# A change to a kernel

A Trainium2 kernel in raw Bass. Each change is traced through the code before it is run; then its result is given, and at the end why.

## The inputs

From the reference program:

~~~python
D_MODEL = 1024
BATCH = 1
SEQ = 512
DEPTH = 1
HEAD_DIM = 64
SB_HEADS = 8
SA_HEADS = 8
SA_KV_HEADS = 2
IDX_HEADS = 8
IDX_DIM = 32
TOPK_MAX = 256
Q_BLOCK = 128
D_FF = 4 * D_MODEL
EPS = 1e-6
SB_W = SB_HEADS * HEAD_DIM
SA_QW = SA_HEADS * HEAD_DIM
SA_KVW = SA_KV_HEADS * HEAD_DIM
IDX_QW = IDX_HEADS * IDX_DIM
SPLIT_SIZES = (SB_W, SB_W, SB_W, SA_QW, SA_KVW, SA_KVW, IDX_QW, IDX_DIM, IDX_HEADS, D_MODEL, D_MODEL)
PROJ_W = SB_W * 3 + SA_QW + 2 * SA_KVW + IDX_QW + IDX_DIM + IDX_HEADS + 2 * D_MODEL
kernel_name = "hybrid_stickbreak_dsa_gated_block"
_drawn_inputs = setup_inputs
def setup_inputs(seed: int = 0) -> dict:
    key = jax.random.key(seed)
    ks = jax.random.split(key, 16)
    L = DEPTH
    def nrm(k, shape, fan_in):
        return jax.random.normal(k, shape, jnp.float32) * (fan_in ** -0.5)
    def gain(k, shape):
        return 1.0 + 0.02 * jax.random.normal(k, shape, jnp.float32)
    return {
        "x": jax.random.normal(ks[0], (BATCH, SEQ, D_MODEL), jnp.float32),
        "norm_mix": gain(ks[1], (L, D_MODEL)),
        "w_in": nrm(ks[2], (L, D_MODEL, PROJ_W), D_MODEL),
        "q_norm_sb": gain(ks[3], (L, HEAD_DIM)),
        "k_norm_sb": gain(ks[4], (L, HEAD_DIM)),
        "q_norm_sa": gain(ks[5], (L, HEAD_DIM)),
        "k_norm_sa": gain(ks[6], (L, HEAD_DIM)),
        "w_branch_sb": nrm(ks[7], (L, SB_W, D_MODEL), SB_W),
        "w_branch_sa": nrm(ks[8], (L, SA_QW, D_MODEL), SA_QW),
        "w_out": nrm(ks[9], (L, D_MODEL, D_MODEL), D_MODEL),
        "norm_mlp": gain(ks[10], (L, D_MODEL)),
        "w_ff1": nrm(ks[11], (L, D_MODEL, D_FF), D_MODEL),
        "w_ff2": nrm(ks[12], (L, D_FF, D_MODEL), D_FF),
    }
def setup_inputs(seed=0):
    import zlib
    import numpy as np
    out = dict(_drawn_inputs(seed))
    spreads = {}
    factors = {'q_norm_sb': 8.0, 'k_norm_sb': 8.0, 'q_norm_sa': 8.0, 'k_norm_sa': 8.0, 'norm_mlp': 3.367}
    for name, (base, spread) in spreads.items():
        noise = np.random.default_rng([zlib.crc32(name.encode()), seed]).standard_normal(out[name].shape)
        drawn = base * np.exp(spread * noise) if base else spread * noise
        out[name] = __import__('jax').numpy.asarray(drawn.astype(out[name].dtype))
    for name, factor in factors.items():
        out[name] = (out[name] * factor).astype(out[name].dtype)
    return out
~~~

## The kernel

This version passes the check below. Parts that the changes do not touch are left out, as marked.

~~~python
from contextlib import ExitStack
import concourse.bass as bass
from concourse import mybir
ALU = mybir.AluOpType
ACT = mybir.ActivationFunctionType
AX = mybir.AxisListType
F32 = mybir.dt.float32
F32R = mybir.dt.float32r
I32 = mybir.dt.int32
BF16 = mybir.dt.bfloat16
P = 128
S = 512
D = 1024
FF = 4 * D
TB = S // P
KD = D // P
HD = 64
# ... lines 18 to 25 left out
C_QSB, C_KSB, C_VSB, C_QSA, C_KVI = 0, 512, 1024, 1536, 2048
C_KW = 2560
C_GATE = 2600
RAW, CUT, SLAB = 4, 2, 2048
GROUPS = [C_KVI, C_QSB, C_KSB, C_QSA, C_VSB]
KVI, QSB, KSB, QSA, VSB = range(5)
SL_PROJ = 0
SL_GATE = SL_PROJ + 2 * len(GROUPS)
# ... lines 34 to 41 stand in the diff
def block_kernel(nc, x, norm_mix, w_in, q_norm_sb, k_norm_sb, q_norm_sa, k_norm_sa,
                 w_branch_sb, w_branch_sa, w_out, norm_mlp, w_ff1, w_ff2, out):
    ctx = ExitStack()
    with ctx:
        def sb(name, shape, dt, where=ctx):
            return where.enter_context(nc.sbuf_tensor(name, shape, dt))
        def sem(name):
            return ctx.enter_context(nc.semaphore(name))
# ... lines 50 to 60 left out
        b_hi = sb("b_hi", [P, KD, S], F32R, late)
        b_lo = sb("b_lo", [P, KD, S], F32R, late)
        cut3_hi = sb("cut3_hi", [P, SLAB], F32R, late)
        cut3_lo = sb("cut3_lo", [P, SLAB], F32R, late)
        late.close()
        sb("under_attention_and_mlp", [P, 24, S], F32)
        cut_hi = sb("cut_hi", [P, CUT, SLAB], F32R)
        cut_lo = sb("cut_lo", [P, CUT, SLAB], F32R)
        a_hi = sb("a_hi", [P, KD, S], F32R)
        a_lo = sb("a_lo", [P, KD, S], F32R)
        raw = sb("raw", [P, RAW, SLAB], F32)
        stacks = ExitStack()
        sb("below_k_stack", [P, 5, S], F32, stacks)
        k_stack = sb("k_stack", [P, S], F32R, stacks)
# ... lines 75 to 80 stand in the diff
        oT_sb = qo_sb[:, 0::2, :]
        qT_sa = sb("qT_sa", [P, 4, S], F32)
        ident = sb("ident", [P, P], F32)
        const_f = sb("const_f", [P, 3, P], F32)
# ... lines 85 to 105 left out
        def slot(j, n=1):
            return gates[:, j:j + n, :].rearrange("p a b -> p (a b)")
        x_tok = gates[:, 0:8, :].rearrange("p (m a) b -> p m (a b)", m=TB)
        xres = x_tok
        SQ = 8
# ... lines 111 to 117 stand in the diff
        q_parts = [t[:, 0:2 * S].rearrange("p (a b) -> p a b", a=2) for t in (sp_hi, sp_lo)]
        k_parts = [slot(3).bitcast(F32R), slot(4).bitcast(F32R)]
        q_in, k_in = gates[:, 8:16, :], slot(5)
        kw_raw = lg[:, 0, 0:320].rearrange("p (k c) -> p k c", k=KD)
        gain_rows = lg[0:20, 0, 384:512]
        kw_hi, kw_lo = (t[:, 0:320].rearrange("p (k c) -> p k c", k=KD) for t in (sp_hi, sp_lo))
        rel = [lg_flat[:, j * S:(j + 1) * S] for j in range(2)]
# ... lines 125 to 132 left out
        def bank(j, a=0, b=S):
            return ps[:, j * S + a:j * S + b]
# ... lines 135 to 138 left out
        raw_in = [sem(f"raw_in{j}") for j in range(RAW)]
        hi_done = sem("hi_done")
        lo_done = sem("lo_done")
        half_done = sem("half_done")
# ... lines 143 to 204 left out
        br_out = sem("br_out")
        mg_sum = sem("mg_sum")
        mg_hi = sem("mg_hi")
# ... lines 208 to 220 stand in the diff
        x_d = x[0]
        win, wsb, wsa, wout, wf1, wf2 = w_in[0], w_branch_sb[0], w_branch_sa[0], w_out[0], w_ff1[0], w_ff2[0]
        def slab_source(i):
            if i < SL_GATE:
                g, half = divmod(i - SL_PROJ, 2)
                return [(0, P, 4, rows(win, half * 512, 4, GROUPS[g], 512))]
            if i < SL_BR:
                return [(0, P, 8, rows(win, 0, 8, C_GATE + 256 * (i - SL_GATE), 256))]
            if i < SL_OUT:
                q = i - SL_BR
                c0 = 512 * (q // 2)
                if q % 2 == 0:
# ... lines 233 to 246 stand in the diff
        def slab_used(i):
            if i < SL_GATE:
                g, half = divmod(i - SL_PROJ, 2)
                return (proj_done, 4 * g + 4) if half or g == 0 else (half_done, g)
            if i < SL_BR:
# ... lines 252 to 294 stand in the diff
            cut = nc.vector.tensor_tensor(cut_slot(i, cut_lo, part, parts), raw[:, i % RAW, part * w:(part + 1) * w],
                                          cut_slot(i, cut_hi, part, parts).bitcast(F32), ALU.subtract)
            if part == parts - 1:
                cut.then_inc(lo_done, 1)
        def stationary_weights(i, k, nk, col, dst, rhs_hi, rhs_lo, start, stop):
            w_hi = cut_slot(i, cut_hi, k, nk)[:, col:col + P]
            w_lo = cut_slot(i, cut_lo, k, nk)[:, col:col + P]
            nc.tensor.matmul(dst, w_hi, rhs_hi, start=start, stop=False)
            nc.tensor.matmul(dst, w_hi, rhs_lo, start=False, stop=False)
            return nc.tensor.matmul(dst, w_lo, rhs_hi, start=False, stop=stop)
        def moving_weights(i, k, dst, l_hi, l_lo, start, stop):
            w_hi, w_lo = cut_slot(i, cut_hi, k, 4), cut_slot(i, cut_lo, k, 4)
            nc.tensor.matmul(dst, l_hi, w_hi, start=start, stop=False)
            nc.tensor.matmul(dst, l_hi, w_lo, start=False, stop=False)
            return nc.tensor.matmul(dst, l_lo, w_hi, start=False, stop=stop)
# ... lines 310 to 314 left out
        def _(sp):
            def load(i):
                if i >= RAW:
                    sp.wait_ge(lo_done, i - RAW + 1)
                for p0, np_, nk, src in slab_source(i):
                    dst = raw[p0:p0 + np_, i % RAW, :].rearrange("p (k c) -> p k c", k=nk)
                    sp.dma_start(dst, src).then_inc(raw_in[i % RAW], 16)
            sp.dma_start(x_tok[:, 0, :], x_d[0:P, :]).then_inc(x_in[0], 16)
            sp.dma_start(gain_rows[0:8, :], norm_mix[0].rearrange("(a b) -> a b", b=P)).then_inc(gains_in, 16)
            sp.dma_start(gain_rows[8:16, :], norm_mlp[0].rearrange("(a b) -> a b", b=P)).then_inc(gains_in, 16)
# ... lines 325 to 328 left out
            sp.dma_start(x_tok[:, 1, :], x_d[P:2 * P, :]).then_inc(x_in[1], 16)
            load(1)
            for m in range(2, TB):
                sp.dma_start(x_tok[:, m, :], x_d[m * P:(m + 1) * P, :]).then_inc(x_in[m], 16)
            sp.dma_start(kw_raw, rows(win, 0, 8, C_KW, 40)).then_inc(kw_in, 16)
            for i in range(2, 6):
                load(i)
            sp.wait_ge(kix_out, 1)
            for quad in range(4):
                p = slice(IXD * quad, IXD * quad + IXD)
                sp.dma_start(k_in[p, :], k_parts[quad % 2][0:IXD, :].bitcast(F32)).then_inc(ix_stacked, 16)
            sp.wait_ge(tr_out, 4)
            for quad in range(4):
                p = slice(IXD * quad, IXD * quad + IXD)
                for h in range(4):
                    sp.dma_start(q_in[p, h::4, :],
                                 q_parts[quad // 2][IXD * h:IXD * h + IXD, :, :].bitcast(F32)).then_inc(ix_stacked, 16)
            for i in range(6, SL_OUT + 4):
                load(i)
# ... lines 348 to 371 stand in the diff
            count = [0]
            def link(ins):
                count[0] += 1
# ... lines 375 to 418 left out
            for n in range(32):
# ... lines 420 to 423 left out
                if n % 8 == 0:
                    if b:
                        pool.wait_ge(mask_ready, b)
                    link(pool.tensor_scalar(bias, dist[:, (3 - b) * P:S], -0.5, None, ALU.mult))
                    pool.tensor_tensor(bias, bias, topmask[b], ALU.add).then_inc(bias_done, 1)
                else:
                    pool.wait_ge(bias_done, n)
                    pool.tensor_scalar(bias, sa_bias[(n - 1) % 4][:, 0:w], 2.0 ** (sa_head(n - 1) - sa_head(n)), None,
                                       ALU.mult).then_inc(bias_done, 1)
            for f in range(8):
                pool.wait_ge(br_out, 8 * (f // 4) + 4 + f % 4 + 1)
# ... lines 435 to 445 stand in the diff
            def norm_square(m, src, junk):
                A(junk, src, ACT.Square, accum_out=row_ss[:, m:m + 1]).then_inc(row_sq, 1)
            def norm_hi(u, dst):
                m, hf = divmod(u % 8, 2)
                act.wait_ge(nt_gained, u + 1)
                A(dst[:, 4 * hf:4 * hf + 4, m * P:(m + 1) * P],
                  rows_t(u).rearrange("p (a b) -> p a b", a=4), ACT.Copy).then_inc(nt_hi, 1)
            nc.scalar.preload_act_table_set("natural_log_exp_and_others")
            for m in range(TB):
# ... lines 455 to 458 left out
                if m == 0:
                    act.wait_ge(gain_t, 1)
                    A(gain[:, :], bank(7, 0, 20), ACT.Copy).then_inc(gain_ready, 1)
# ... lines 462 to 475 left out
            def square(n):
                g, m = divmod(n, TB)
                act.wait_ge(proj_done, n + 1)
                if n >= 1:
                    act.wait_ge(ss_done, n)
                w = P if g == KVI else S
                A(slot(2)[:, 0:w], bank(m, 0, w), ACT.Square).then_inc(sq_done, 1)
            def turned(n):
# ... lines 484 to 490 left out
                else:
                    dst, gj = {QSB: (q_sb, 16), KSB: (kT_sb, 17), QSA: (qT_sa, 18)}[g]
# ... lines 493 to 568 left out
            for n in range(32 + 2):
# ... lines 570 to 574 left out
                if n >= 2:
# ... lines 576 to 582 left out
                    A(pT[u % 2][:, q % 2, 0:b + 1, q % 4 // 2, :],
                      bank(2 + q % 2, 0, (b + 1) * P).rearrange("p (a b) -> p a b", b=P), ACT.Copy).then_inc(pt_out, 1)
# ... lines 585 to 595 left out
            for c in range(8):
                if c == 4:
                    act.wait_ge(osa_out, 8)
                A(b_hi[:, c, :], (oT_sb if c < 4 else qT_sa)[:, c % 4, :], ACT.Copy).then_inc(o_hi, 1)
            gate_out(15)
            gate_sigmoid(15)
            act_cut(SL_BR + 1)
            for q in range(4):
                if q < 4:
                    act_cut(SL_BR + 2 + q)
                if q % 2:
                    for j in range(4):
                        f = 4 * (q // 2) + j
                        act.wait_ge(mg_sum, f + 1)
# ... lines 610 to 616 stand in the diff
                    act.wait_ge(row_sq, TB + m)
                    norm_square(TB + m, xres[:, m, :], slot(14, 2))
# ... lines 619 to 643 stand in the diff
            def link(ins):
                count[0] += 1
                ins.then_inc(dve_self, 1)
                dve.wait_ge(dve_self, count[0])
            V = nc.vector
            dve.wait_ge(ident_done, 1)
            dve.wait_ge(const_made, 1)
            V.memset(cold_b[:, :], 0.0)
            V.tensor_copy(const_r[:, :, :], const_f[:, 0:2, :])
            V.tensor_copy(ident_b, ident[:, :])
            V.tensor_copy(mask_b, mask_f).then_inc(const_cut, 1)
            def norm_scale(m, dst, src):
                dve.wait_ge(row_ready, m + 1)
                V.tensor_scalar(dst, src, row_r[:, m:m + 1], None, ALU.mult).then_inc(row_scaled, 1)
            def norm_gain(u, g0):
# ... lines 659 to 662 left out
                V.tensor_tensor(rows_t(u).rearrange("p (a b) -> p a b", a=4),
                                bank(4 + u % 2).rearrange("p (a b) -> p a b", a=4),
                                gain[:, g0 + 4 * hf:g0 + 4 * hf + 4].unsqueeze(2).to_broadcast([P, 4, P]),
                                ALU.mult).then_inc(nt_gained, 1)
            def norm_lo(u, hi, lo):
                m, hf = divmod(u % 8, 2)
                at = (slice(None), slice(4 * hf, 4 * hf + 4), slice(m * P, (m + 1) * P))
# ... lines 670 to 853 left out
            for c in range(8):
                dve.wait_ge(o_hi, c + 1)
                V.tensor_tensor(b_lo[:, c, :], (oT_sb if c < 4 else qT_sa)[:, c % 4, :],
                                b_hi[:, c, :].bitcast(F32), ALU.subtract).then_inc(o_cut, 1)
            dve_cut(SL_BR + 1)
            for q in range(4):
                dve_cut(SL_BR + 2 + q)
                dve.wait_ge(*((gsb_ready, 8) if q % 2 == 0 else (gsa_ready, 4 * (q // 2) + 4)))
                for j in range(4):
                    f = 8 * (q % 2) + 4 * (q // 2) + j
                    dve.wait_ge(br_done, 4 * q + j + 1)
                    V.tensor_tensor(gates[:, f, :], bank(4 * (q % 2) + j), gates[:, f, :], ALU.mult).then_inc(br_out, 1)
                if q % 2:
                    for j in range(4):
                        f = 4 * (q // 2) + j
                        dve.wait_ge(mg_hi, f + 1)
                        V.tensor_tensor(a_lo[:, f, :], gates[:, f, :], a_hi[:, f, :].bitcast(F32),
                                        ALU.subtract).then_inc(mg_cut, 1)
            def add_to_x(n, m):
                part = xres[:, m, n * 512:(n + 1) * 512]
                return V.tensor_tensor(part, bank(m), part, ALU.add)
            dve_cut(SL_OUT + 2)
            for m in range(TB):
                dve.wait_ge(x2_in[m], 16)
# ... lines 878 to 884 stand in the diff
                    add_to_x(1, m).then_inc(wo_out, 1)
# ... lines 886 to 921 stand in the diff
            def norm_turn(m, src):
                pe.wait_ge(row_scaled, m + 1)
                for hf in range(2):
# ... lines 925 to 927 left out
                    for k in range(4):
                        t = T.transpose(bank(4 + u % 2, k * P, (k + 1) * P),
# ... lines 930 to 938 left out
            T.transpose(bank(7, 0, 20), gain_rows[:, :], ident[0:20, 0:20]).then_inc(gain_t, 1)
            def slab_ready(i):
                pe.wait_ge(lo_done, i + 1)
            def project_part(g, half, m, between=None):
                for k in range(4):
                    kk, t = 4 * half + k, slice(m * P, (m + 1) * P)
                    mm = moving_weights(SL_PROJ + 2 * g + half, k, bank(m), a_hi[:, kk, t], a_lo[:, kk, t],
# ... lines 946 to 949 left out
            def project(g, half, index=False):
                slab_ready(SL_PROJ + 2 * g + half)
                for m in range(TB):
# ... lines 953 to 958 left out
                    mm = project_part(g, half, m, (lambda k: index_logits(u0 + k)) if index and u0 >= 0 else None)
# ... lines 960 to 965 left out
            def turn(n):
# ... lines 967 to 989 left out
            for k in range(KD):
                T.matmul(bank(6)[0:40, :], kw_hi[:, k, :], a_hi[:, k, :], start=(k == 0), stop=False)
                T.matmul(bank(6)[0:40, :], kw_hi[:, k, :], a_lo[:, k, :], start=False, stop=False)
                mm = T.matmul(bank(6)[0:40, :], kw_lo[:, k, :], a_hi[:, k, :], start=False, stop=(k == KD - 1))
# ... lines 994 to 1097 left out
            def sa_values(u):
# ... lines 1099 to 1102 left out
                for i in range(b + 1):
                    for g in range(SAKV):
                        mm = T.matmul(bank(4 + u % 2, 0, 2 * P)[64 * g:64 * g + 64, :], v_sa[:, i, 64 * g:64 * g + 64],
# ... lines 1106 to 1122 left out
            for q in range(4):
                i = SL_BR + q
                slab_ready(i)
                for j in range(4):
# ... lines 1127 to 1130 left out
                    for k in range(4):
# ... lines 1132 to 1134 left out
                        mm = stationary_weights(i, k, 4, j * P, bank(4 * (q % 2) + j), b_hi[:, c, :], b_lo[:, c, :],
                                                start=(k == 0), stop=(k == 3))
                    mm.then_inc(br_done, 1)
            def out_part(n, half, m):
                for k in range(4):
                    kk, t = 4 * half + k, slice(m * P, (m + 1) * P)
                    if n == 0 and m == 0:
                        pe.wait_ge(mg_cut, kk + 1)
                    mm = moving_weights(SL_OUT + 2 * n + half, k, bank(m), a_hi[:, kk, t], a_lo[:, kk, t],
# ... lines 1144 to 1147 left out
            for m in range(TB):
                mm = out_part(0, 0, m)
            mm.then_inc(half_done, 1)
            slab_ready(SL_OUT + 1)
            for m in range(TB):
                out_part(0, 1, m).then_inc(wo_done, 1)
            for m in range(2):
                pe.wait_ge(wo_out, m + 1)
                out_part(1, 0, m)
            slab_ready(SL_OUT + 3)
            for m in range(TB):
                if m >= 2:
                    pe.wait_ge(wo_out, m + 1)
                    out_part(1, 0, m)
# ... lines 1162 to 1208 stand in the diff
def kernel(**inputs):
    import numpy as _np
    import concourse.bacc as _bacc
# ... lines 1212 to 1226 left out
~~~

## The check

Each version is built for the chip and then run in the instruction-level simulator with its race detector on. The run must end, and the outputs must be finite and agree with the reference within bounds. A version can fail by a data race, a semaphore race, a deadlock, NaN or inf, wrong values, a read of memory that it has not written, or a refusal by the build. The simulator fills memory that was never written with NaN and refuses most reads of bytes that still belong to an earlier tile.

## Change 1, to the kernel above

~~~diff
--- before.py
+++ after.py
@@ -34,8 +34,12 @@
 SL_BR = SL_GATE + 8
 SL_OUT = SL_BR + 4
 SL_FF = SL_OUT + 4
-FG = 4
-SL_END = SL_FF + 8 * FG
+FG = 8
+A11, S2, A12, S1, S4, S3, A22 = range(7)
+LAST = [0, 2, 1, 3, 4, 5, 6]
+LAST_CUT = [3, 0, 1, 2, 5, 6, 4]
+HI = [A11, A12, S1, S2, S3, S4, A22]
+HI_LAST = [A11, A12, S1, S2, S3, S4, A22]
 ZCOL = [0, 512, 1024, 896]
 ZW = 1280
 WARM = (8, 27)
@@ -75,6 +79,11 @@
         sb("below_q_stack", [P, 2, S], F32, stacks)
         q_stack = sb("q_stack", [P, IXH, S], F32R, stacks)
         stacks.close()
+        homes = ExitStack()
+        sb("below_home", [P, 12, S], F32, homes)
+        home_hi = sb("home_hi", [P, 2 * S], F32R, homes)
+        home_lo = sb("home_lo", [P, 2 * S], F32R, homes)
+        homes.close()
         gates = sb("gates", [P, 16, S], F32)
         qo_sb = sb("qo_sb", [P, SBH, S], F32)
         q_sb = qo_sb[:, 0::2, :]
@@ -111,7 +120,26 @@
         def rows_t(u):
             return slot((10 if u < 8 else 12) + u % 2)
         xn2 = [slot(8, 2), slot(10, 2)]
-        ff_sq, ff_relu = [slot(12), slot(13)], [slot(14), slot(15)]
+        hid = qo_sb[:, 0:4, :]
+        hid_e, hid_o = hid[:, 0::2, :], hid[:, 1::2, :]
+        h11, h21, h12, h22 = (t[:, :, a:a + 256] for t in (hid_e, hid_o) for a in (0, 256))
+        sums = qo_sb[:, 4:8, :].rearrange("p q (j t) -> p q j t", j=2)
+        sum_of = {S1: sums[:, 0], S2: sums[:, 1], S3: sums[:, 2], S4: sums[:, 3]}
+        left = {A11: h11, A12: h12, A22: h22, **sum_of}
+        left_hi, left_lo = (t[:, 0:7, :].rearrange("p q (j t) -> p q j t", j=2) for t in (a_hi, a_lo))
+        raw_f, raw_w = [raw[:, (SL_FF + j) % RAW, :] for j in (0, 1)], [raw[:, (SL_FF + j) % RAW, :] for j in (2, 3)]
+        b11, b12, b21, b22 = (r.rearrange("p (j n c) -> p n j c", j=2, n=2)[:, n] for r in raw_w for n in (0, 1))
+        def pair(t):
+            return t.rearrange("p (j c) -> p j c", j=2)
+        t1, t2 = (pair(qT_sa[:, 2 * j:2 * j + 2, :].rearrange("p a b -> p (a b)")) for j in (0, 1))
+        t3, t4 = pair(slot(10, 2)), t2
+        right = {A11: b11, S2: t2, A12: b21, S1: t1, S4: b22, S3: t3, A22: t4}
+        zsum = [slot(8), slot(9)]
+        home3 = [(pair(cut3_hi[:, a:a + 1024]), pair(cut3_lo[:, a:a + 1024])) for a in (0, 1024)] + [
+            (pair(home_hi[:, :]), pair(home_lo[:, :]))]
+        home4 = [(pair(cut_hi[:, s, a:a + 1024]), pair(cut_lo[:, s, a:a + 1024])) for s in range(2) for a in (0, 1024)]
+        home = [home3[j] for j in (1, 2, 0, 1, 2, 0, 2)]
+        home_last = [home3[1], home4[0], home3[0], home4[1], home3[2], home4[2], home4[3]]
         tok = [slot(0), slot(1)]
         kw_sb = slot(6)
         lg_flat = lg[:, :, :].rearrange("p a b -> p (a b)")
@@ -208,13 +236,20 @@
         mg_cut = sem("mg_cut")
         wo_done = sem("wo_done")
         wo_out = sem("wo_out")
+        f_hi = sem("f_hi")
+        f_lo = sem("f_lo")
         f1_done = sem("f1_done")
         f1_relu = sem("f1_relu")
         f1_sq = sem("f1_sq")
-        f1_hi = sem("f1_hi")
-        f1_cut = sem("f1_cut")
-        f2_done = sem("f2_done")
-        f2_out = sem("f2_out")
+        s_made = sem("s_made")
+        l_hi = sem("l_hi")
+        l_lo = sem("l_lo")
+        t_made = sem("t_made")
+        r_hi = sem("r_hi")
+        r_lo = sem("r_lo")
+        prod_done = sem("prod_done")
+        drained = sem("drained")
+        x_final = sem("x_final")
         y_out = sem("y_out")
         def rows(w, r0, nk, c0, nc_):
             return w[r0:r0 + nk * P, c0:c0 + nc_].rearrange("(k p) c -> p k c", p=P)
@@ -233,14 +268,8 @@
                     return [(0, P, 4, rows(wsb, 0, 4, c0, 512))]
                 return [(64 * g, 64, 4, wsa[256 * g:256 * g + 256, c0:c0 + 512].rearrange("(r d) c -> d r c", d=HD))
                         for g in range(SAKV)]
-            if i < SL_FF:
-                n, half = divmod(i - SL_OUT, 2)
-                return [(0, P, 4, rows(wout, half * 512, 4, n * 512, 512))]
-            g, j = divmod(i - SL_FF, 8)
-            if j < 4:
-                return [(0, P, 8, rows(wf1, 0, 8, 1024 * g + 256 * j, 256))]
-            n, half = divmod(j - 4, 2)
-            return [(0, P, 4, rows(wf2, 1024 * g + half * 512, 4, n * 512, 512))]
+            n, half = divmod(i - SL_OUT, 2)
+            return [(0, P, 4, rows(wout, half * 512, 4, n * 512, 512))]
         def slab_arrived(i):
             n = sum(len(slab_source(j)) for j in range(i % RAW, i + 1, RAW))
             return raw_in[i % RAW], 16 * n
@@ -252,43 +281,28 @@
                 return gate_done, 2 * (i - SL_GATE) + 2
             if i < SL_OUT:
                 return br_done, 4 * (i - SL_BR) + 4
-            if i < SL_FF:
-                n, half = divmod(i - SL_OUT, 2)
-                return (wo_done, 4 * n + 4) if half or n == 1 else (half_done, len(GROUPS))
-            g, j = divmod(i - SL_FF, 8)
-            if j < 4:
-                return f1_done, 8 * g + 2 * j + 2
-            n, half = divmod(j - 4, 2)
-            return (f2_done, 8 * g + 4 * n + 4) if half else (half_done, len(GROUPS) + 2 * g + n + 1)
-        def of_group(at, j, g):
-            semaphore, first = at(SL_FF + 8 + j)
-            step = at(SL_FF + 16 + j)[1] - first
-            return semaphore, step * (g - 1) + first
+            n, half = divmod(i - SL_OUT, 2)
+            return (wo_done, 4 * n + 4) if half or n == 1 else (half_done, len(GROUPS))
+        def ff_arrived(j, g):
+            return raw_in[(SL_FF + j) % RAW], 16 * g + slab_arrived(SL_FF - RAW + j)[1] + 16
+        def ff_slab(n, half):
+            if isinstance(n, int) and n == 0 and half == 0:
+                return cut3_hi[:, :], cut3_lo[:, :]
+            return cut_hi[:, half, :], cut_lo[:, half, :]
+        def prod_end(g, q, last=False):
+            return 14 * g + 2 * (LAST.index(q) if last else q) + 2
         def cut_slot(i, part, k, nk):
             w = SLAB // nk
-            slab = part[:, i % CUT, :]
-            if i == SL_FF:
-                slab = cut3_hi if part is cut_hi else cut3_lo
-            return slab[:, k * w:(k + 1) * w]
+            return part[:, i % CUT, k * w:(k + 1) * w]
         def act_cut(i, part=0, parts=1):
             if part == 0:
                 nc.scalar.wait_ge(*slab_arrived(i))
-                if i >= CUT and i != SL_FF:
+                if i >= CUT:
                     nc.scalar.wait_ge(*slab_used(i - CUT))
             w = SLAB // parts
             cut = nc.scalar.activation(cut_slot(i, cut_hi, part, parts), raw[:, i % RAW, part * w:(part + 1) * w], ACT.Copy)
             if part == parts - 1:
                 cut.then_inc(hi_done, 1)
-        def act_cut_ff(g, j):
-            i = SL_FF + 8 + j
-            nc.scalar.wait_ge(*of_group(slab_arrived, j, g))
-            nc.scalar.wait_ge(*of_group(lambda n: slab_used(n - CUT), j, g))
-            nc.scalar.activation(cut_slot(i, cut_hi, 0, 1), raw[:, i % RAW, :], ACT.Copy).then_inc(hi_done, 1)
-        def dve_cut_ff(g, j):
-            i = SL_FF + 8 + j
-            nc.vector.wait_ge(hi_done, 8 * g + SL_FF + j + 1)
-            nc.vector.tensor_tensor(cut_slot(i, cut_lo, 0, 1), raw[:, i % RAW, :], cut_slot(i, cut_hi, 0, 1).bitcast(F32),
-                                    ALU.subtract).then_inc(lo_done, 1)
         def dve_cut(i, part=0, parts=1):
             nc.vector.wait_ge(hi_done, i + 1)
             w = SLAB // parts
@@ -348,24 +362,48 @@
             for m in range(TB):
                 sp.wait_ge(mg_cut, 4 * (m // 2) + 4)
                 sp.dma_start(xres[:, m, :], x_d[m * P:(m + 1) * P, :]).then_inc(x2_in[m], 16)
-            for i in range(SL_FF, SL_FF + 8):
-                load(i)
-            with sp.Fori(1, FG) as g:
-                for j in range(8):
-                    i = SL_FF + 8 + j
-                    sp.wait_ge(lo_done, 8 * g + SL_FF + j - RAW + 1)
-                    if j < 4:
-                        src = wf1[:, bass.ds(1024 * g + 256 * j, 256)].rearrange("(k p) c -> p k c", p=P)
-                    else:
-                        n, half = divmod(j - 4, 2)
-                        src = wf2[bass.ds(1024 * g + half * 512, 512), n * 512:(n + 1) * 512].rearrange("(k p) c -> p k c", p=P)
-                    dst = raw[:, i % RAW, :].rearrange("p (k c) -> p k c", k=8 if j < 4 else 4)
-                    sp.dma_start(dst, src).then_inc(raw_in[i % RAW], 16)
-            for n in range(2):
-                for m in range(TB):
-                    sp.wait_ge(f2_out, 8 * (FG - 1) + 4 * n + m + 1)
-                    sp.dma_start(out[0, m * P:(m + 1) * P, n * 512:(n + 1) * 512],
-                                 xres[:, m, n * 512:(n + 1) * 512]).then_inc(y_out, 16)
+            def load_f(n, half):
+                j = (SL_FF + half) % RAW
+                sp.dma_start(raw[:, j, :].rearrange("p (k c) -> p k c", k=8),
+                             wf1[:, bass.ds(512 * n + 256 * half, 256)].rearrange("(k p) c -> p k c", p=P)
+                             ).then_inc(raw_in[j], 16)
+            def load_w(n, half):
+                j = (SL_FF + 2 + half) % RAW
+                sp.dma_start(raw[:, j, :].rearrange("p (j c) -> p j c", j=2),
+                             wf2[bass.ds(512 * n, 512), :].rearrange("(j h p) c -> h p j c", h=2, p=P)[half]
+                             ).then_inc(raw_in[j], 16)
+            for half in range(2):
+                sp.wait_ge(lo_done, SL_FF - RAW + half + 1)
+                load_f(0, half)
+            for half in range(2):
+                sp.wait_ge(lo_done, SL_FF - 2 + half + 1)
+                load_w(0, half)
+            sp.wait_ge(f_lo, 1)
+            load_f(1, 0)
+            sp.wait_ge(f_lo, 2)
+            load_f(1, 1)
+            def load_round(g, f0=True, rest=True):
+                if f0:
+                    sp.wait_ge(f_lo, 2 * g + 3)
+                    load_f(g + 2, 0)
+                if rest:
+                    sp.wait_ge(t_made, 4 * g + 2)
+                    sp.wait_ge(r_lo, 7 * g + 1)
+                    load_w(g + 1, 0)
+                    if f0:
+                        sp.wait_ge(f_lo, 2 * g + 4)
+                        load_f(g + 2, 1)
+                    sp.wait_ge(t_made, 4 * g + 4)
+                    sp.wait_ge(r_lo, 7 * g + 5)
+                    load_w(g + 1, 1)
+            load_round(0)
+            with sp.Fori(1, FG - 2) as g:
+                load_round(g)
+            load_round(FG - 2, f0=False)
+            for u, (m, n) in enumerate(((0, 0), (1, 0), (0, 1), (1, 1), (2, 1), (3, 1), (2, 0), (3, 0))):
+                sp.wait_ge(x_final, u + 1)
+                sp.dma_start(out[0, m * P:(m + 1) * P, n * 512:(n + 1) * 512],
+                             xres[:, m, n * 512:(n + 1) * 512]).then_inc(y_out, 16)
             sp.wait_ge(y_out, 16 * 8)
         @block.gpsimd
         def _(pool):
@@ -435,11 +473,34 @@
                 pool.tensor_tensor(gates[:, f, :], gates[:, f, :], gates[:, 8 + f, :], ALU.add).then_inc(mg_sum, 1)
             for m in range(TB):
                 rows_rsqrt(TB + m)
-            with pool.Fori(0, FG) as g:
-                for c in range(KD):
-                    pool.wait_ge(f1_hi, 8 * g + c + 1)
-                    pool.tensor_tensor(a_lo[:, c, :], ff_sq[c % 2], a_hi[:, c, :].bitcast(F32),
-                                       ALU.subtract).then_inc(f1_cut, 1)
+            def add_left(out, a, b, op):
+                return pool.tensor_tensor(out, a, b, op)
+            def left_low(g, q, at, turn):
+                pool.wait_ge(l_hi, 7 * g + at.index(q) + 1)
+                return pool.tensor_tensor(left_lo[:, q], left[q], left_hi[:, q].bitcast(F32), ALU.subtract).then_inc(l_lo, 1)
+            pool_g = [0]
+            def left_parts(g, last=False):
+                hi = HI_LAST if last else HI
+                pool.wait_ge(f1_sq, 4 * g + 4)
+                if last:
+                    left_low(g, A11, hi, 0)
+                    left_low(g, A12, hi, 1)
+                pool.tensor_tensor(sum_of[S1], h21, h22, ALU.add).then_inc(s_made, 1)
+                if not last:
+                    left_low(g, A11, hi, 0)
+                pool.wait_ge(s_made, 4 * g + 1)
+                pool.tensor_tensor(sum_of[S2], sum_of[S1], h11, ALU.subtract).then_inc(s_made, 1)
+                pool.tensor_tensor(sum_of[S3], h11, h21, ALU.subtract).then_inc(s_made, 1)
+                left_low(g, S2, hi, 1)
+                pool.wait_ge(s_made, 4 * g + 2)
+                pool.tensor_tensor(sum_of[S4], h12, sum_of[S2], ALU.subtract).then_inc(s_made, 1)
+                if not last:
+                    left_low(g, A12, hi, 2)
+                for q in (S1, S4, S3, A22):
+                    left_low(g, q, hi, q)
+            with pool.Fori(0, FG - 1) as g:
+                left_parts(g)
+            left_parts(FG - 1, last=True)
         @block.scalar
         def _(act):
             A = nc.scalar.activation
@@ -610,7 +671,10 @@
                         A(a_hi[:, f, :], gates[:, f, :], ACT.Copy).then_inc(mg_hi, 1)
             act_cut(SL_OUT + 2)
             act_cut(SL_OUT + 3)
-            act_cut(SL_FF)
+            def f_high(n, half):
+                act.wait_ge(*ff_arrived(half, n))
+                A(ff_slab(n, half)[0], raw_f[half], ACT.Copy).then_inc(f_hi, 1)
+            f_high(0, 0)
             for m in range(TB + 1):
                 if m < TB:
                     act.wait_ge(wo_out, 4 + m + 1)
@@ -619,25 +683,95 @@
                 if m >= 1:
                     norm_hi(8 + 2 * (m - 1), b_hi)
                     norm_hi(9 + 2 * (m - 1), b_hi)
-            act_cut(SL_FF + 1)
-            def ff1_hidden(g, c):
-                act.wait_ge(f1_done, 8 * g + c + 1)
-                A(ff_relu[c % 2], bank(6 + c % 2), ACT.Relu).then_inc(f1_relu, 1)
-                act.wait_ge(f1_sq, 8 * g + c + 1)
-                A(a_hi[:, c, :], ff_sq[c % 2], ACT.Copy).then_inc(f1_hi, 1)
-            for j in range(6):
-                if j < 4:
-                    ff1_hidden(0, 2 * j)
-                    ff1_hidden(0, 2 * j + 1)
-                act_cut(SL_FF + j + 2)
-            with act.Fori(1, FG) as g:
-                act_cut_ff(g, 0)
-                act_cut_ff(g, 1)
-                for j in range(6):
-                    if j < 4:
-                        ff1_hidden(g, 2 * j)
-                        ff1_hidden(g, 2 * j + 1)
-                    act_cut_ff(g, j + 2)
+            def relu(n, c, first=False):
+                act.wait_ge(f1_done, 4 * n + c + 1)
+                if not first:
+                    act.wait_ge(s_made, 4 * (n - 1) + (3 if c % 2 == 0 else 4))
+                    act.wait_ge(l_lo, 7 * (n - 1) + (1 if c % 2 == 0 else 7))
+                A(hid[:, c, :], bank(6 + c % 2), ACT.Relu).then_inc(f1_relu, 1)
+            def left_high(n, q, first=False):
+                if q in (A11, A12, A22):
+                    act.wait_ge(f1_sq, 4 * n + 4)
+                else:
+                    act.wait_ge(s_made, 4 * n + q_made[q])
+                if not first:
+                    act.wait_ge(prod_done, prod_end(n - 1, q))
+                A(left_hi[:, q], left[q], ACT.Copy).then_inc(l_hi, 1)
+            q_made = {S1: 1, S2: 2, S3: 3, S4: 4}
+            t_turn = {S1: 1, S3: 2, S2: 3, A22: 4}
+            home_of = {A11: (-1, S1), S2: (-1, A22), A12: (-1, S3), S1: (0, A11), S4: (0, S2), S3: (0, A12), A22: (0, S4)}
+            def right_high(g, q, first=False, last=False):
+                if q in (A11, A12, S4):
+                    act.wait_ge(*ff_arrived(2 if q == A11 else 3, g))
+                else:
+                    act.wait_ge(t_made, 4 * g + t_turn[q])
+                if last:
+                    if q == A11:
+                        act.wait_ge(prod_done, prod_end(g - 1, S1))
+                    elif q == A12:
+                        act.wait_ge(prod_done, prod_end(g - 1, S3))
+                    elif q == S4:
+                        act.wait_ge(prod_done, prod_end(g - 1, A22))
+                    elif q in (S2, S1):
+                        act.wait_ge(f1_done, 4 * g + 2)
+                    else:
+                        act.wait_ge(f1_done, 4 * g + 4)
+                elif first and q in (A11, A12):
+                    act.wait_ge(f1_done, 2)
+                elif not (first and q == S2):
+                    back, user = home_of[q]
+                    act.wait_ge(prod_done, prod_end(g + back, user))
+                A((home_last if last else home)[q][0], right[q], ACT.Copy).then_inc(r_hi, 1)
+            act.wait_ge(wo_done, 8)
+            f_high(0, 1)
+            relu(0, 0, first=True)
+            relu(0, 1, first=True)
+            f_high(1, 0)
+            relu(0, 2, first=True)
+            right_high(0, A11, first=True)
+            relu(0, 3, first=True)
+            left_high(0, A11, first=True)
+            def act_round(g, first=False, last=False):
+                if not last:
+                    right_high(g, S2, first)
+                for q in (A12, S1, S2):
+                    left_high(g, q, first)
+                if not last:
+                    right_high(g, A12, first)
+                    act.wait_ge(f1_done, 4 * g + 4)
+                    f_high(g + 1, 1)
+                    relu(g + 1, 0)
+                for q in (S3, S4, A22):
+                    left_high(g, q, first)
+                if last:
+                    for q in LAST_CUT[4:]:
+                        right_high(g, q, last=True)
+                    return
+                right_high(g, S1)
+                right_high(g, S4)
+                relu(g + 1, 1)
+            def act_round_end(g, final=False):
+                if not final:
+                    act.wait_ge(f1_done, 4 * (g + 1) + 2)
+                    f_high(g + 2, 0)
+                right_high(g, S3)
+                relu(g + 1, 2)
+                right_high(g, A22)
+                if final:
+                    for q in LAST_CUT[0:4]:
+                        right_high(g + 1, q, last=True)
+                else:
+                    right_high(g + 1, A11)
+                relu(g + 1, 3)
+                left_high(g + 1, A11)
+            act_round(0, first=True)
+            act_round_end(0)
+            with act.Fori(1, FG - 2) as g:
+                act_round(g)
+                act_round_end(g)
+            act_round(FG - 2)
+            act_round_end(FG - 2, final=True)
+            act_round(FG - 1, last=True)
         @block.vector
         def _(dve):
             count = [0]
@@ -878,7 +1012,11 @@
                 dve.wait_ge(wo_done, m + 1)
                 add_to_x(0, m).then_inc(wo_out, 1)
             dve_cut(SL_OUT + 3)
-            dve_cut(SL_FF)
+            def f_low(n, half):
+                dve.wait_ge(f_hi, 2 * n + half + 1)
+                hi, lo = ff_slab(n, half)
+                V.tensor_tensor(lo, raw_f[half], hi.bitcast(F32), ALU.subtract).then_inc(f_lo, 1)
+            f_low(0, 0)
             for m in range(TB + 1):
                 if m < TB:
                     dve.wait_ge(wo_done, 4 + m + 1)
@@ -886,36 +1024,105 @@
                     norm_scale(TB + m, xn2[m % 2], xres[:, m, :])
                 if m >= 1:
                     norm_block(TB + m - 1, 8, b_hi, b_lo)
-            dve_cut(SL_FF + 1)
-            def ff1_square(g, c, first=False):
-                dve.wait_ge(f1_relu, 8 * g + c + 1)
-                if not first:
-                    dve.wait_ge(f1_cut, 8 * g + c - 1)
-                V.scalar_tensor_tensor(out=ff_sq[c % 2], in0=bank(6 + c % 2), scalar=0.0, in1=ff_relu[c % 2],
+            def square(n, c):
+                dve.wait_ge(f1_relu, 4 * n + c + 1)
+                V.scalar_tensor_tensor(out=hid[:, c, :], in0=bank(6 + c % 2), scalar=0.0, in1=hid[:, c, :],
                                        op0=ALU.max, op1=ALU.mult).then_inc(f1_sq, 1)
-            def ff2_add(g, n):
-                for m in range(TB):
-                    dve.wait_ge(f2_done, 8 * g + 4 * n + m + 1)
-                    add_to_x(n, m).then_inc(f2_out, 1)
-            for j in range(6):
-                if j < 4:
-                    ff1_square(0, 2 * j, j == 0)
-                    ff1_square(0, 2 * j + 1, j == 0)
-                if j == 5:
-                    ff2_add(0, 0)
-                dve_cut(SL_FF + j + 2)
-            with dve.Fori(1, FG) as g:
-                dve_cut_ff(g, 0)
-                ff2_add(g - 1, 1)
-                dve_cut_ff(g, 1)
-                for j in range(6):
-                    if j < 4:
-                        ff1_square(g, 2 * j)
-                        ff1_square(g, 2 * j + 1)
-                    if j == 5:
-                        ff2_add(g, 0)
-                    dve_cut_ff(g, j + 2)
-            ff2_add(FG - 1, 1)
+            def right_low(g, turn, q, last=False):
+                dve.wait_ge(r_hi, 7 * g + turn + 1)
+                hi, lo = (home_last if last else home)[q]
+                V.tensor_tensor(lo, right[q], hi.bitcast(F32), ALU.subtract).then_inc(r_lo, 1)
+            def t1_t3(g):
+                dve.wait_ge(*ff_arrived(2, g))
+                V.tensor_tensor(t1, b12, b11, ALU.subtract).then_inc(t_made, 1)
+                dve.wait_ge(*ff_arrived(3, g))
+                V.tensor_tensor(t3, b22, b12, ALU.subtract).then_inc(t_made, 1)
+            def t2_made(g):
+                dve.wait_ge(t_made, 4 * g + 1)
+                V.tensor_tensor(t2, b22, t1, ALU.subtract).then_inc(t_made, 1)
+            def t4_made(g):
+                dve.wait_ge(t_made, 4 * g + 3)
+                V.tensor_tensor(t4, b21, t2, ALU.subtract).then_inc(t_made, 1)
+            BANK = {A11: 0, A12: 0, S2: 2, S3: 2, A22: 2, S1: 4, S4: 4}
+            PART = {A12: (0, 0), S1: (2, 1), S4: (0, 1), S3: (2, 1), A22: (2, 0)}
+            def drain(g, q, first=False, last=False):
+                for t in range(2):
+                    dve.wait_ge(prod_done, prod_end(g, q, last) - 1 + t)
+                    src = bank(BANK[q] + t)
+                    if q in (A11, S2):
+                        if first and q == A11:
+                            add = V.tensor_copy(zsum[t], src)
+                        else:
+                            add = V.tensor_tensor(zsum[t], src, zsum[t], ALU.add)
+                    else:
+                        m, n = PART[q]
+                        part = xres[:, m + t, n * 512:(n + 1) * 512]
+                        add = V.tensor_tensor(part, src, part, ALU.add)
+                    add.then_inc(x_final if last and q in (A12, S4, S3, A22) else drained, 1)
+            def add_z(m, n):
+                for t in range(2):
+                    part = xres[:, m + t, n * 512:(n + 1) * 512]
+                    V.tensor_tensor(part, part, zsum[t], ALU.add)
+            f_low(0, 1)
+            square(0, 0)
+            square(0, 1)
+            t1_t3(0)
+            t2_made(0)
+            f_low(1, 0)
+            square(0, 2)
+            right_low(0, 0, A11)
+            square(0, 3)
+            def dve_round(g, first=False):
+                right_low(g, 1, S2)
+                t4_made(g)
+                right_low(g, 2, A12)
+                square(g + 1, 0)
+                drain(g, A11, first)
+                drain(g, S2)
+                right_low(g, 3, S1)
+                f_low(g + 1, 1)
+                right_low(g, 4, S4)
+                square(g + 1, 1)
+                drain(g, A12)
+                right_low(g, 5, S3)
+                drain(g, S1)
+            def dve_round_end(g, final=False):
+                if not final:
+                    f_low(g + 2, 0)
+                t1_t3(g + 1)
+                square(g + 1, 2)
+                drain(g, S4)
+                right_low(g, 6, A22)
+                drain(g, S3)
+                t2_made(g + 1)
+                if final:
+                    for turn, q in enumerate(LAST_CUT[0:4]):
+                        right_low(g + 1, turn, q, last=True)
+                    t4_made(g + 1)
+                else:
+                    right_low(g + 1, 0, A11)
+                square(g + 1, 3)
+                drain(g, A22)
+            dve_round(0, first=True)
+            dve_round_end(0)
+            with dve.Fori(1, FG - 2) as g:
+                dve_round(g)
+                dve_round_end(g)
+            dve_round(FG - 2)
+            dve_round_end(FG - 2, final=True)
+            drain(FG - 1, A11, last=True)
+            for turn in range(4, 7):
+                right_low(FG - 1, turn, LAST_CUT[turn], last=True)
+            drain(FG - 1, A12, last=True)
+            drain(FG - 1, S2, last=True)
+            dve.wait_ge(drained, 14 * (FG - 1) + 4)
+            add_z(0, 1)
+            drain(FG - 1, S1, last=True)
+            add_z(2, 1)
+            drain(FG - 1, S4, last=True)
+            add_z(2, 0)
+            drain(FG - 1, S3, last=True)
+            drain(FG - 1, A22, last=True)
         @block.tensor
         def _(pe):
             T = nc.tensor
@@ -1162,47 +1369,72 @@
                 out_part(1, 1, m).then_inc(wo_done, 1)
                 if m >= 1:
                     norm_turn(TB + m - 1, xn2[(m - 1) % 2])
-            def ff1_part(c, t0, t1, slab):
+            def ff1_part(n, c, a, b):
+                w_hi, w_lo = ff_slab(n, c // 2)
+                dst = bank(6 + c % 2, a, b)
                 for k in range(KD):
-                    mm = stationary_weights(slab, k, KD, (c % 2) * P,
-                                            bank(6 + c % 2, t0, t1), b_hi[:, k, t0:t1], b_lo[:, k, t0:t1],
-                                            start=(k == 0), stop=(k == KD - 1))
+                    w = slice(256 * k + (c % 2) * P, 256 * k + (c % 2) * P + P)
+                    T.matmul(dst, w_hi[:, w], b_hi[:, k, a:b], start=(k == 0), stop=False)
+                    T.matmul(dst, w_hi[:, w], b_lo[:, k, a:b], start=False, stop=False)
+                    mm = T.matmul(dst, w_lo[:, w], b_hi[:, k, a:b], start=False, stop=(k == KD - 1))
                 return mm
-            slab_ready(SL_FF)
+            def ff1(n, c, a=0):
+                if c % 2 == 0:
+                    pe.wait_ge(f_lo, 2 * n + c // 2 + 1)
+                pe.wait_ge(f1_sq, 4 * n + c - 1)
+                ff1_part(n, c, a, S).then_inc(f1_done, 1)
+            BANK = {A11: 0, A12: 0, S2: 2, S3: 2, A22: 2, S1: 4, S4: 4}
+            BEFORE = {A11: (-1, A12), S2: (-1, A22), S1: (-1, S4), A12: (0, A11), S4: (0, S1), S3: (0, S2), A22: (0, S3)}
+            def product(g, q, first=False, last=False):
+                hi, lo = (home_last if last else home)[q]
+                pe.wait_ge(r_lo, 7 * g + (LAST_CUT.index(q) if last else q) + 1)
+                pe.wait_ge(l_lo, 7 * g + (LAST.index(q) if last else q) + 1)
+                opens = q in (A11, S2, S1, S3)
+                back, before = BEFORE[q]
+                for t in range(2):
+                    if last and before == S3:
+                        pe.wait_ge(x_final, 4 + t + 1)
+                    elif not (first and back):
+                        pe.wait_ge(drained, drained_by(g + back, before, t, last and not back))
+                    for j in range(2):
+                        l_h, l_l = (part[:, q, j, t * P:(t + 1) * P] for part in (left_hi, left_lo))
+                        dst = bank(BANK[q] + t)
+                        T.matmul(dst, l_h, hi[:, j, :], start=opens and j == 0, stop=False, skip_group_check=True)
+                        T.matmul(dst, l_h, lo[:, j, :], start=False, stop=False, skip_group_check=True)
+                        mm = T.matmul(dst, l_l, hi[:, j, :], start=False, stop=(j == 1), skip_group_check=True)
+                    mm.then_inc(prod_done, 1)
+            def drained_by(g, q, t, last):
+                if last:
+                    return 14 * g + 2 * [A11, S2, S1].index(q) + t + 1
+                return 14 * g + 2 * q + t + 1
+            pe.wait_ge(f_lo, 1)
             pe.wait_ge(nt_cut, 12)
-            ff1_part(0, 0, 256, SL_FF)
+            ff1_part(0, 0, 0, 256)
             norm_turn(TB + 3, xn2[1])
-            ff1_part(1, 0, 256, SL_FF)
+            ff1_part(0, 1, 0, 256)
             pe.wait_ge(nt_cut, 16)
-            def ff_group(g, first=False):
-                i0 = SL_FF + (0 if first else 8)
-                for c in range(8):
-                    if c % 2 == 0:
-                        pe.wait_ge(lo_done, 8 * g + SL_FF + c // 2 + 1)
-                    if not (first and c < 2):
-                        pe.wait_ge(f1_sq, 8 * g + c - 1)
-                    ff1_part(c, 256 if first and c < 2 else 0, S, i0 + c // 2).then_inc(f1_done, 1)
-                for q in range(4):
-                    n, half = divmod(q, 2)
-                    pe.wait_ge(lo_done, 8 * g + SL_FF + 4 + q + 1)
-                    for m in range(TB):
-                        if half == 0 and first and n == 0:
-                            pe.wait_ge(wo_out, 5 + m)
-                        elif half == 0:
-                            pe.wait_ge(f2_out, 8 * g + 4 * n + m - 3)
-                        for k in range(4):
-                            kk, t = 4 * half + k, slice(m * P, (m + 1) * P)
-                            if n == 0 and m == 0:
-                                pe.wait_ge(f1_cut, 8 * g + kk + 1)
-                            mm = moving_weights(i0 + 4 + q, k, bank(m), a_hi[:, kk, t], a_lo[:, kk, t],
-                                                start=(kk == 0), stop=(kk == 7))
-                        if half == 1:
-                            mm.then_inc(f2_done, 1)
-                    if half == 0:
-                        mm.then_inc(half_done, 1)
-            ff_group(0, first=True)
-            with pe.Fori(1, FG) as g:
-                ff_group(g)
+            ff1_part(0, 0, 256, S).then_inc(f1_done, 1)
+            ff1_part(0, 1, 256, S).then_inc(f1_done, 1)
+            ff1(0, 2)
+            ff1(0, 3)
+            pe.wait_ge(wo_out, 8)
+            def pe_round(g, first=False):
+                ff1(g + 1, 0)
+                product(g, A11, first)
+                product(g, S2, first)
+                ff1(g + 1, 1)
+                product(g, A12, first)
+                product(g, S1, first)
+                ff1(g + 1, 2)
+                product(g, S4, first)
+                product(g, S3, first)
+                ff1(g + 1, 3)
+                product(g, A22, first)
+            pe_round(0, first=True)
+            with pe.Fori(1, FG - 1) as g:
+                pe_round(g)
+            for q in LAST:
+                product(FG - 1, q, last=True)
 _INS = ["x", "norm_mix", "w_in", "q_norm_sb", "k_norm_sb", "q_norm_sa", "k_norm_sa",
         "w_branch_sb", "w_branch_sa", "w_out", "norm_mlp", "w_ff1", "w_ff2"]
 _OUTS = [((1, S, D), "float32")]
~~~

### Trace

1. Hunks in order.
   - Constants: `FG` 4→8, seven product names, orders `LAST`, `LAST_CUT`, `HI`.
   - Buffers: `home_hi/lo` laid under `gates`; views `hid` and `sums` in `qo_sb`; `left_hi/lo` in `a_hi/a_lo`; `t1`, `t2` in `qT_sa`; `t3` in slots 10–11; `zsum` in slots 8–9; `home3` and `home4` in `cut3`, `home` and `cut`.
   - Semaphores: `f_hi` … `x_final` replace `f1_hi`, `f1_cut`, `f2_*`.
   - Slab helpers stop at `SL_FF`; `ff_arrived`, `ff_slab`, `prod_end` are new.
   - SP: new loads and output order. Pool: sums and low parts. ScalarE: relu and high parts. VectorE: squares, right sums, low parts, drains. PE: ff1 interleaved with seven products in banks 0–5.

2. Algebra. S1=h21+h22, S2=S1−h11, S3=h11−h21, S4=h12−S2; t1=b12−b11, t2=b22−t1, t3=b22−b12, t4=b21−t2. These are Winograd's forms with t4 negated. Bank 0 holds A11·b11, then A12·b21 is added, giving C11 for `(0,0)`. Bank 4 holds S1·t1, drained to `(2,1)`, then S4·b22 is added and drained to `(0,1)`. Bank 2 holds S2·t2 (to `zsum`), then S3 reopens it (to `(2,1)`), then A22·t4 is added (to `(2,0)`). `zsum` = P1+P6 goes to `(0,1)`, `(2,1)`, `(2,0)`. All four quadrants are right. "(j h p) c -> h p j c" gives half 0 blocks 0 and 2, matching `hid_e`.

3. Accumulating after a drain: `opens` covers A11, S2, S1, S3. A12 has start False onto bits A11 set in the same bank, and VectorE reads change no bits. The Trainium skill's PSUM page allows a synchronised read in mid-group. Closed.

4. Space and aliases. `below_home` 12·S plus 2S+2S equals the 16·S of `gates`, so `home_hi` is slots 12–13 and `home_lo` 14–15. Could `rows_t` (12, 13) still be read at the first S2 cut? That cut waits `t_made` 3, whose VectorE producer follows `square(0,1)`, which follows `f1_done` 2, which follows `nt_cut` 16. The junk in slot 14 is an earlier ScalarE write. `t3` and `zsum` over `xn2` lie behind the same chain. `cut3` reuse for A11 and A12 waits `f1_done` 2. `cut` reuse waits `wo_done` 8. Closed.

5. Count orders. ScalarE left order is A11, A12, S1, S2, S3, S4, A22 = `HI`. Pool low order is 0..6, or A11, A12, S2, … = `LAST` at the end. Right cuts run 0..6, or S1, A11, S2, A12, S3, A22, S4 = `LAST_CUT`. PE products run 0..6, then `LAST`. `prod_end(7, A12, last)` = 98+2+2 = 102, the second product. Agree.

6. Raw slots. `ff_arrived(j,g)` is the slot's last old count plus 16(g+1). `load_w(g+1,0)` waits `t_made` 4g+2 and `r_lo` 7g+1: t1, t3 and the A11 cut are the readers of b11 and b12. Half 1 waits 4g+4 and 7g+5: t4, A12 and S4. `load_f(g+2,h)` waits `f_lo` 2g+3+h, the cut of (g+1,h). First loads need at most `lo_done` = SL_FF, which all old cuts reach. At g=6 only w is loaded. Closed.

7. Overwrites of `hid`. relu(g+1,0) waits `s_made` 4g+3 and `l_lo` 7g+1: S1, S2, S3 and A11 are the even users. Odd c waits 4g+4 and 7g+7, covering S4, A12, A22. ScalarE's own reads come earlier in its order. t4 overwrites t2 after `right_low(S2)`, which waited `r_hi`. `t2_made(g+1)` follows `right_low(A22)`. `t1_t3(g+1)` follows the S1 and S3 lows. Closed.

8. Homes. home3[0] serves A12 then S3, [1] A11 then S1, [2] S2, S4, A22; each `home_of` entry names the previous user. In the last group `cut[0]` halves wait `f1_done` 30 and `cut[1]` halves 32; A11, A12 and S4 wait products S1, S3 and A22 of group 6. Closed.

9. Deadlock, middle group g=3. ScalarE: S2 cut waits `t_made` 15; left A12, S1, S2; A12 cut; `f_high(4,1)`; relu(4,0) waits `f1_done` 17, first in PE's round. VectorE: S2 low, t4, A12 low, square(4,0), then drains A11 and S2. PE reaches those with `r_lo` 23 and `l_lo` 23. S1's cut waits product A11, S4's waits S2; relu(4,1) waits ff1(4,1), before A12 on PE. S3's cut waits A12, A22's waits S4. SP needs `t_made` 16 and `r_lo` 26, all in `dve_round`, so `t1_t3(4)` is fed. No cycle.

10. Deadlock, end. At g=6 ScalarE's final cuts wait products S1 and S3 of 6, which precede ff1(7,3); relu(7,3) follows. VectorE's four lows precede square(7,3), and ScalarE issues those cuts first. Last products wait `drained` 99–104 and `x_final` 5, 6; `x_final` order A12, S4, S3, A22 matches SP's output list. Closed.

11. Bank reuse: each product waits for the earlier occupant's drain of the same t; ff1 waits `f1_sq` 4n+c−1 for the square of c−2. The first products wait `wo_out` 8 and follow `nt_cut` 16, clearing banks 0–5. Closed.

12. VectorE reading its own writes. In rounds `drain(g, A11)` writes zsum[0], zsum[1]; `drain(g, S2)` then reads zsum[0]. Is that ordered by a semaphore? S2's product waits `drained` only for A22 of g−1, so no semaphore orders it. At the end `add_z(2, 1)` also reads what drain S1 wrote, with no wait, and drain S3 later reads that sum. By contrast `dve.wait_ge(drained, 14 * (FG - 1) + 4)` guards the first `add_z`.

13. Weight of step 12. The Trainium skill's VectorE page says a same-engine read after write is not made safe by the drain, but that one intervening VectorE op removes the staleness. Each pair has one: the other t lies between. So values hold by that measurement; whether the detector asks for a semaphore regardless stays open.

14. Pool's own chains are waited: `s_made` 4g+1 before S2, 4g+2 before S4; low parts go through `l_hi`. Operands are legal: Pool touches SBUF only, VectorE has one PSUM input, matmul outputs are at most 512 fp32 wide.

15. Weighing. Counts, aliases, algebra and queue order close. The riskiest access is the read of zsum[0] in `drain(g, S2)`, closed only by the intervening write of zsum[1] rather than by a wait. If a fault exists, a reported data race there comes first. The forecast is a pass, with real doubt on that point.

Verdict before the run: it passes the check (chance of passing: 63 in 100).

### Result

The version failed with a data race.

~~~text
RaceCondition: Single-core race (core 0)
READ(gates) without proper synchronization with prior op WRITE(gates) which is DVE instruction #471, but this READ is only synchronized with DVE instructions through #467.
Prior Instruction I-2573 : DVE TensorCopy wait:S[prod_done]>=1 out=[dt.float32@gates_set+4096:[[8192, 128], [1, 512]]] in=[dt.float32@ps_set:[[4096, 128], [1, 512]]]  update:S[drained]++1
Current Instruction I-2577 : DVE TensorTensor wait:S[prod_done]>=3 out=[dt.float32@gates_set+4096:[[8192, 128], [1, 512]]] in=[dt.float32@ps_set+1024:[[4096, 128], [1, 512]], dt.float32@gates_set+4096:[[8192, 128], [1, 512]]] op=AluOpType.add  update:S[drained]++1
~~~

## Trying a fix

Step 12 found this. I-2573 is `drain(0, A11, first)` writing `zsum[0]`; I-2577 is `drain(0, S2)` reading it, with only `prod_done` 3 waited for. Each needs its own completed `drained` count. Step 12's two `(2, 1)` accesses at the end need waits as well.

~~~diff
--- before.py
+++ after.py
@@ -1049,4 +1049,6 @@
                 for t in range(2):
                     dve.wait_ge(prod_done, prod_end(g, q, last) - 1 + t)
+                    if q == S2:
+                        dve.wait_ge(drained, 14 * g + t + 1)
                     src = bank(BANK[q] + t)
                     if q in (A11, S2):
@@ -1119,7 +1121,9 @@
             add_z(0, 1)
             drain(FG - 1, S1, last=True)
+            dve.wait_ge(drained, 14 * (FG - 1) + 6)
             add_z(2, 1)
             drain(FG - 1, S4, last=True)
             add_z(2, 0)
+            dve.wait_ge(x_final, 4)
             drain(FG - 1, S3, last=True)
             drain(FG - 1, A22, last=True)
~~~

The A11 drains raise `drained` to 14g+1 and 14g+2, so each S2 drain waits for the matching write. Count 104 covers both last S1 drains; `x_final` 4 comes from S4's second drain, issued after `add_z(2, 1)`. All increments awaited precede their waits on VectorE, so no deadlock arises. Other repeated sums are ordered through PE's waits. The remaining risk is a fault elsewhere that the early stop hid. Chance of passing: 84 in 100.

The patched version failed with a data race.

~~~text
RaceCondition: Single-core race (core 0)
WRITE(gates) without proper synchronization with prior op READ(gates) which is DVE instruction #481, but this WRITE is only synchronized with DVE instructions through #477.
Prior Instruction I-2595 : DVE TensorTensor wait:S[r_hi]>=6 out=[dt.float32r@cut3_lo_set:[[2048, 128], [1, 1024]]] in=[dt.float32@gates_set+5120:[[8192, 128], [1, 1024]], dt.float32@cut3_hi_set:[[2048, 128], [1, 1024]]] op=AluOpType.subtract  update:S[r_lo]++1
Current Instruction I-2605 : DVE TensorTensor wait:S[raw_in1]>=160 out=[dt.float32@gates_set+5120:[[8192, 128], [1, 1024]]] in=[dt.float32@raw_set+2560:[[8192, 128], [1024, 2], [1, 512]], dt.float32@raw_set+512:[[8192, 128], [1024, 2], [1, 512]]] op=AluOpType.subtract  update:S[t_made]++1
~~~

### A second try, on top of the first

The first fault is gone; this one was hidden behind it. I-2595 (DVE #481) is `right_low(0, 5, S3)`, reading `t3` in slots 10 and 11. I-2605 is the second instruction of `t1_t3(1)`, overwriting `t3`. It waits for `raw_in1` at 160, whose load waited only for `r_lo` 5, the S4 cut (#477); the S3 cut is `r_lo` 6. The change's reuse of `t3` set it off, and step 7 took VectorE order as enough. A repair must await `r_lo` 7g+6 before `t1_t3(g + 1)`. The same slip: `t2_made(g + 1)` overwrites what the A22 cut read, `r_lo` 7g+7, while S3's product shows only 7g+6. `t4_made` overwrites what the S2 cut read, 7g+2 in rounds; in the last group four cuts precede it, giving 7g+11 from the round before.

~~~diff
--- before.py
+++ after.py
@@ -1077,4 +1077,5 @@
             def dve_round(g, first=False):
                 right_low(g, 1, S2)
+                dve.wait_ge(r_lo, 7 * g + 2)
                 t4_made(g)
                 right_low(g, 2, A12)
@@ -1092,4 +1093,5 @@
                 if not final:
                     f_low(g + 2, 0)
+                dve.wait_ge(r_lo, 7 * g + 6)
                 t1_t3(g + 1)
                 square(g + 1, 2)
@@ -1097,8 +1099,10 @@
                 right_low(g, 6, A22)
                 drain(g, S3)
+                dve.wait_ge(r_lo, 7 * g + 7)
                 t2_made(g + 1)
                 if final:
                     for turn, q in enumerate(LAST_CUT[0:4]):
                         right_low(g + 1, turn, q, last=True)
+                    dve.wait_ge(r_lo, 7 * g + 11)
                     t4_made(g + 1)
                 else:
~~~

Each awaited `r_lo` increment belongs to a cut issued earlier on VectorE, so the waits cannot deadlock and every overwrite of `t1` to `t4` follows its last VectorE read. The counts 7g+2, 7g+6, 7g+7 and 7g+11 match the cut order in both round forms. The sums on Pool and the `hid` overwrites are ordered through `l_lo`, `s_made` and `f1_sq`. Doubt remains over later groups and the final drains, which no run has reached. Chance of passing: 80 in 100.

The patched version passed the check.

The run confirms all waits together; no run tried the final drain waits, 7g+7, 7g+2 or 7g+11 alone, nor was the version run on a chip. It orders both reported pairs by semaphore and keeps the change's products and buffers. "waited only for `r_lo` 5" is false: that load also waited `t_made` 4 and `f_lo` 4. The 7g+11 wait includes A12's cut; S2's is 7g+10. The second run passed group 0's `t4_made` without its added wait, so the runs do not show that this wait is needed.

## Why change 1 failed

Issue order on VectorE is not counted as synchronization: a read of what an earlier VectorE instruction wrote needs an explicit drain between the two or a wait that the write's own or a later increment satisfies. The second run refused the overwrite of `t3`, which an earlier VectorE instruction had read, for the same lack of a wait; it does not show that the detector refuses every such overwrite. Before the change, PE waited `f2_out` or `wo_out` before the product behind each `ff2_add` sum into `xres`.

On a chip the first pair is less clear. The VectorE page says the drain does not make read-after-write safe, yet one intervening VectorE op removed the staleness, and the copy to `zsum[1]` intervenes.

The trace in hindsight. Step 12 found the exact pair. Step 13 answered with staleness on the chip, "Each pair has one: the other t lies between. So values hold by that measurement", and left open whether the detector asks for a semaphore. Step 15's false step was to count the read as closed by the intervening write and to forecast a pass under a check that runs with a race detector.

The printed code pointed the other way. `t2_made` waits `t_made` 4·g + 1 for `t1` although `t3` is issued in between, and `link` waits `dve_self` after its own instruction. The first `add_z` is guarded with `drained`. The same care is missing in `drain`.

Step 12 also named the `add_z(2, 1)` read and S3's later read of its sum; both got waits in the patched version. The last drains of S4 and A22 also read sums of `add_z`, but PE orders them: S4's product waits `drained` 103 and 104, raised after `add_z(0, 1)`, and A22's waits `x_final` 5 and 6, raised after `add_z(2, 0)`.

Step 7 closed the overwrites of `t2` and `t3` by VectorE's issue order alone. The second run refused that for `t3`; `t2_made(g + 1)` after the A22 cut has the same form. For `t1` the conclusion held, since `drain(g, S1)` waits for a product that waited `r_lo` 7g+4.

To carry over. When a change makes one VectorE instruction read an SBUF buffer that an earlier VectorE instruction wrote, or overwrite one that it read, look for a wait, direct or through another engine, that the earlier instruction's own or a later increment meets. An instruction in between may hide the staleness on the chip, but it did not satisfy the race detector here.
